# A change to a kernel

A Trainium2 kernel in raw Bass. Each change is traced through the code before it is run; then its result is given, and at the end why.

## The inputs

From the reference program:

~~~python
D_MODEL = 1024
BATCH = 1
SEQ = 256
DEPTH = 2
D_MIX = D_MODEL
N_MIXERS = 4
D_GROUP = D_MIX // N_MIXERS
MLA_HEADS = 4
MLA_Q_RANK = D_MODEL // 4
MLA_KV_RANK = D_MODEL // 8
MLA_NOPE = 64
MLA_ROPE = 32
MLA_V = D_GROUP // MLA_HEADS
ROPE_THETA = 10000.0
CONV_WIDTH = 3
CONV_CH = D_GROUP
POOL_WINDOWS = (2, 4, 8, 16)
POOL_GROUPS = len(POOL_WINDOWS)
POOL_CH = D_GROUP // POOL_GROUPS
SWA_HEADS = 4
SWA_KV_HEADS = 2
SWA_HEAD_DIM = D_GROUP // SWA_HEADS
SWA_WINDOW = 128
BLOCK = 128
D_FF = -(-8 * D_MODEL // (3 * 256)) * 256
RMS_EPS = 1e-6
IN_SPLITS = (MLA_Q_RANK, MLA_KV_RANK, MLA_ROPE,
             CONV_CH, CONV_CH, CONV_CH,
             D_GROUP,
             SWA_HEADS * SWA_HEAD_DIM,
             SWA_KV_HEADS * SWA_HEAD_DIM,
             SWA_KV_HEADS * SWA_HEAD_DIM)
D_IN = sum(IN_SPLITS)
CHUNK = 64
SSD_HEAD_DIM = 64
SSD_WIDTH = D_MODEL // 2
SSD_HEADS = SSD_WIDTH // SSD_HEAD_DIM
SSD_GROUPS = 2
SSD_HPG = SSD_HEADS // SSD_GROUPS
TOP_K = 2
def setup_inputs(seed=0):
    out = dict(first_inputs(seed))
    for name, value in second_inputs(seed + 1).items():
        if name != "x":
            out[name + "_2"] = value
    return out
def setup_inputs(seed=0):
    import zlib
    import numpy as np
    out = dict(_drawn_inputs(seed))
    spreads = {}
    factors = {'ssd_conv_b_2': 4.088,
     'ssd_norm_g_2': 4.958,
     'rwkv_w2_2': 4.193,
     'rwkv_a0_2': 4.867,
     'rwkv_ln_g_2': 22.036,
     'rwkv_ln_b_2': 8.0,
     'gla_b_a_2': 5.821,
     'gla_norm_g_2': 8.0,
     'moe_b_rg_2': 22.44,
     'moe_b_re_2': 5.044}
    for name, (base, spread) in spreads.items():
        noise = np.random.default_rng([zlib.crc32(name.encode()), seed]).standard_normal(out[name].shape)
        drawn = base * np.exp(spread * noise) if base else spread * noise
        out[name] = jnp.asarray(drawn.astype(out[name].dtype))
    for name, factor in factors.items():
        out[name] = (out[name] * factor).astype(out[name].dtype)
    return out
~~~

## The kernel

This version passes the check below. Parts that the changes do not touch are left out, as marked.

~~~python
from contextlib import ExitStack
import numpy as np
import concourse.bass as bass
from concourse import mybir
F32 = mybir.dt.float32
F32R = mybir.dt.float32r
BF16 = mybir.dt.bfloat16
ALU = mybir.AluOpType
ACT = mybir.ActivationFunctionType
AX = mybir.AxisListType
P = 128
D = 1024
S = 256
DT = D // P
SB = S // P
DEPTH = 2
# ... lines 17 to 19 left out
HEADS = 4
# ... lines 21 to 25 left out
FT = D_FF // P
# ... lines 27 to 30 left out
C = 32
NCH = S // C
CPB = P // C
IN2_TILES = 21
N_GA = 16
N_TOKM = 8 + 256
IN2_COLS = (IN2_TILES + 1) * P + N_TOKM
N_GROUPS, EPG, N_EXP, EFF = 4, 8, 32, 512
# ... lines 39 to 83 left out
    return np.ascontiguousarray(np.concatenate([np.asarray(m, np.float32) for _, m in parts], 1))
# ... lines 85 to 87 left out
class Chain:
    def __init__(self, eng, sem):
        self.eng, self.sem, self.n = eng, sem, 0
# ... lines 91 to 94 left out
class Stage:
    def __init__(self, nc, name):
        self.nc, self.name, self.ctx, self.sems = nc, name, ExitStack(), []
    def __enter__(self):
        return self
    def __exit__(self, *a):
        numbers = sorted(s.num for s in self.sems)
        at = 0
        while at < len(numbers):
            end = at + 1
            while end < len(numbers) and numbers[end] == numbers[end - 1] + 1:
                end += 1
            self.nc.sync.sem_clear(range(numbers[at], numbers[end - 1] + 1))
            at = end
        self.ctx.close()
    def sem(self, name):
        s = self.ctx.enter_context(self.nc.semaphore(f"{self.name}_{name}"))
        self.sems.append(s)
        return s
    def sb(self, name, shape, dt=F32, **kw):
        return self.ctx.enter_context(self.nc.sbuf_tensor(f"{self.name}_{name}", shape, dt, **kw))
    def ps(self, name, shape, dt=F32):
        return self.ctx.enter_context(self.nc.psum_tensor(f"{self.name}_{name}", shape, dt))
# ... lines 118 to 120 left out
def norm_engines(k, st, x, out, gain, eps, bias=None, tag="n", sq=None, tmp=None, psum=None):
    ln = bias is not None
    if sq is None:
        sq = st.sb(tag + "_sq", [P, DT, S]) if ln or out is x else out
    if tmp is None:
        tmp = [st.sb(tag + "_" + n, [P, S]) for n in ("lnv", "rstd", "mean")[:3 if ln else 2]]
    lnv, rstd, mean = tmp if ln else (*tmp, None)
# ... lines 128 to 133 left out
    sums = st.sem(tag + "_sums")
# ... lines 135 to 194 left out
class Stream:
    def __init__(self, st, tag, sizes, slots, split_slots=2):
        self.sizes, self.slots, self.n2 = sizes, slots, split_slots
        n = max(sizes)
        self.raw = st.sb(tag + "_raw", [P, slots, n])
        self.high = st.sb(tag + "_high", [P, split_slots, n], F32R)
        self.low = st.sb(tag + "_low", [P, split_slots, n], F32R)
        self.loaded = [st.sem(f"{tag}_loaded{i}") for i in range(slots)]
        self.rounded = st.sem(tag + "_rounded")
        self.split = st.sem(tag + "_split")
        self.used = st.sem(tag + "_used")
# ... lines 206 to 219 left out
    def rest(self, dve, i):
# ... lines 221 to 229 left out
def product3(pe, out, stationary, moving, n, split=None):
    (sh, sl), (mh, ml) = stationary, moving
    for kk in range(n):
        if split is not None:
            pe.wait_ge(split, kk + 1)
        pe.matmul(out, sh(kk), mh(kk), start=kk == 0, stop=False)
        pe.matmul(out, sh(kk), ml(kk), start=False, stop=False)
        ins = pe.matmul(out, sl(kk), mh(kk), start=False, stop=kk == n - 1)
    return ins
class Halves:
    def __init__(self, st, tag, n):
        self.high = st.sb(tag + "_high", [P, n, S], F32R)
        self.low = st.sb(tag + "_low", [P, n, S], F32R)
        self.rounded = st.sem(tag + "_rounded")
        self.split = st.sem(tag + "_split")
        self.n = n
# ... lines 246 to 250 left out
    def rest(self, dve, src, step=1):
# ... lines 252 to 261 left out
class Kit:
    def __init__(self, nc, ctx):
        self.nc = nc
        self.x = ctx.enter_context(nc.sbuf_tensor("x_resid", [P, DT, S], F32))
        self.const = ctx.enter_context(nc.sbuf_tensor("const", [P, N_KEPT], F32))
        self.eps_sb = ctx.enter_context(nc.sbuf_tensor("eps_sb", [P, 5], F32))
        self.zero = ctx.enter_context(nc.sbuf_tensor("zero_bank", [P, 512], BF16))
        self.fin_g = ctx.enter_context(nc.sbuf_tensor("fin_g", [P, DT], F32))
        self.ln = ctx.enter_context(nc.sbuf_tensor("ln_gains", [P, DEPTH + 1, 2 * DT], F32))
        self.gains_loaded = ctx.enter_context(nc.semaphore("gains_loaded"))
        self.constants_set = ctx.enter_context(nc.semaphore("constants_set"))
        self.eps = {RMS_EPS: self.eps_sb[:, 0:1], LN_EPS: self.eps_sb[:, 1:2], 64e-5: self.eps_sb[:, 2:3],
                    1e-12: self.eps_sb[:, 3:4], 1.0: self.eps_sb[:, 4:5]}
# ... lines 275 to 280 left out
W_HALF = DT * P
# ... lines 282 to 295 left out
class Ring(Stage):
    SLOTS = 4
    def __init__(self, nc, dram):
        super().__init__(nc, "ring")
        self.dram = dram
        self.raw = self.sb("raw", [P, self.SLOTS, W_UNIT])
        self.high = self.sb("high", [P, AHEAD, W_HALF], F32R)
        self.low = self.sb("low", [P, AHEAD, W_HALF], F32R)
        self.loaded = [self.sem(f"loaded{i}") for i in range(self.SLOTS)]
        self.rounded = self.sem("rounded")
        self.split = self.sem("split")
        self.used = self.sem("used")
        self.issued = 0
    def load_while_split(self, sp, splits, most=N_ALL1):
# ... lines 310 to 326 left out
    def rest(self, dve, n):
# ... lines 328 to 336 left out
class First(Stage):
    def __init__(self, nc, a):
        super().__init__(nc, "first")
        self.vecs = self.sb("vecs", [P, DEPTH, N_V1])
        self.const1 = self.sb("const1", [P, N_CONST - N_KEPT])
        self.both = self.sb("x_split", [P, 2, DT, S], F32R)
        self.high, self.low = self.both[:, 0], self.both[:, 1]
        self.sq = self.sb("sq", [P, DT, S])
        self.lnv = self.sb("lnv", [P, S])
        self.rstd = self.sb("rstd", [P, S])
        self.x_loaded = [self.sem(f"x_loaded{i}") for i in range(2)]
        self.vec_loaded = self.sem("vec_loaded")
        self.ones_loaded = self.sem("ones_loaded")
        self.const_loaded = self.sem("const_loaded")
# ... lines 351 to 368 left out
class PreNorm:
    def __init__(self, k, st, f, gain, bank, first):
        self.k, self.f, self.gain, self.bank, self.first = k, f, gain, bank, first
        self.rounded = st.sem("x_rounded")
        self.split = st.sem("x_split")
        self.squares = st.sem("squares")
        self.sums = st.sem("sums")
        self.ln_done = st.sem("ln_done")
        self.rstd_ready = st.sem("rstd_ready")
# ... lines 378 to 396 left out
    def rest(self, dve):
# ... lines 398 to 405 left out
    def sum(self, pe):
        if self.first:
            pe.wait_ge(self.f.ones_loaded, 16)
        for t in range(DT):
            pe.wait_ge(self.squares, t + 1)
            ins = pe.matmul(self.bank[:, 0:S], self.k.c("ones"), self.f.sq[:, t], start=t == 0, stop=t == DT - 1)
        ins.then_inc(self.sums, 1)
# ... lines 413 to 416 left out
def one_tile(pe, out, w, f, split=None):
    for kk in range(DT):
# ... lines 419 to 424 left out
def wide_tile(pe, bank, w, f, split=None):
    out = bank.rearrange("p (a s) -> p a s", a=2)
    for kk in range(DT):
# ... lines 428 to 436 left out
def stage_mix1(nc, k, f, ring, zero, L, a):
    with Stage(nc, f"mix{L}") as st:
        base = L * N_LAYER1
        first = L == 0
        vecs = f.vecs[:, L]
# ... lines 442 to 448 left out
        g_lnv = st.sb("g_lnv", [P, 4, S])
        g_rstd = st.sb("g_rstd", [P, 4, S])
# ... lines 451 to 470 left out
        rot, sq, ct = prob[:, 0], f.sq, s16[:, :, 16:]
# ... lines 472 to 490 left out
        with nc.Block() as block:
            @block.sync
            def _(sp):
# ... lines 494 to 500 left out
            def _(gp):
# ... lines 502 to 530 left out
            def _(dve):
# ... lines 532 to 655 left out
            def _(act):
# ... lines 657 to 682 left out
                def group(i):
# ... lines 684 to 688 left out
                    high, _ = split_y(i)
# ... lines 690 to 760 left out
            def _(pe):
# ... lines 762 to 820 left out
                def output(j):
# ... lines 822 to 902 left out
def stage_ffn1(nc, k, f, ring, zero, L):
    with Stage(nc, f"ffn{L}") as st:
# ... lines 905 to 908 left out
        gu = st.sb("gu", [P, 2, 2, S])
# ... lines 910 to 917 left out
        with nc.Block() as block:
            @block.sync
            def _(sp):
                ring.load_while_split(sp, base + len(order) + AHEAD - LATE)
            @block.vector
            def _(dve):
# ... lines 924 to 927 left out
                for n, (what, i) in enumerate(order):
                    if what == "up":
# ... lines 930 to 932 left out
                        dve.tensor_tensor(gu[:, i % 2], parts[:, :, 0], gu_low[:, i % 2], ALU.add).then_inc(summed, 1)
# ... lines 934 to 936 left out
                        dve.tensor_tensor(gu[:, i % 2], gu[:, i % 2], bc(f.rstd[:], 2, 1), ALU.mult).then_inc(scaled, 1)
                    if n < len(order) - LATE:
                        ring.rest(dve, base + n + AHEAD)
                    if what == "up":
# ... lines 941 to 943 left out
                        dve.tensor_tensor(sig[:, i % 2], sig[:, i % 2], gu[:, i % 2, 1], ALU.mult).then_inc(act_ready, 1)
# ... lines 945 to 954 left out
            def _(act):
# ... lines 956 to 959 left out
                for n, (what, i) in enumerate(order):
# ... lines 961 to 968 left out
                    if what == "up":
# ... lines 970 to 972 left out
                        act.activation(sig[:, i % 2], gu[:, i % 2, 0], ACT.Sigmoid).then_inc(sig_ready, 1)
# ... lines 974 to 976 left out
            def _(pe):
# ... lines 978 to 997 left out
def stage_norm(nc, k, name, gain, bias, eps, store=None):
    with Stage(nc, name) as st:
# ... lines 1000 to 1002 left out
        with nc.Block() as block:
            @block.sync
            def _(sp):
# ... lines 1006 to 1013 left out
            def _(dve):
# ... lines 1015 to 1017 left out
            def _(act):
# ... lines 1019 to 1021 left out
            def _(pe):
                n_pe(pe)
class Units:
    def __init__(self, st, tag, sizes, slots, split_slots, plain):
        self.sizes, self.slots, self.n2, self.plain = sizes, slots, split_slots, plain
        n = max(sizes)
        self.raw = st.sb(tag + "_raw", [P, slots, n])
        if plain < len(sizes):
            self.high = st.sb(tag + "_high", [P, split_slots, n], F32R)
            self.low = st.sb(tag + "_low", [P, split_slots, n], F32R)
        self.loaded = [st.sem(f"{tag}_loaded{i}") for i in range(slots)]
        self.rounded = st.sem(tag + "_rounded")
        self.split = st.sem(tag + "_split")
        self.used = st.sem(tag + "_used")
    def load(self, sp, i, src):
# ... lines 1037 to 1039 left out
        elif last >= self.plain:
            sp.wait_ge(self.split, last - self.plain + 1)
# ... lines 1042 to 1053 left out
    def rest(self, dve, i):
# ... lines 1055 to 1057 left out
        dve.tensor_tensor(self.low[:, i % self.n2, 0:self.sizes[i]], self.raw_of(i),
                          self.high[:, i % self.n2, 0:self.sizes[i]], ALU.subtract).then_inc(self.split, 1)
# ... lines 1060 to 1063 left out
    def ready(self, pe, i):
        if i < self.plain:
            self.landed(pe, i)
        else:
            pe.wait_ge(self.split, i - self.plain + 1)
# ... lines 1069 to 1071 left out
UNIT_SIZES = [DT * P] * 18 + [DT * N_TOKM // 2] * 2 + [DT * P] * 4
def stage_mix2(nc, k, L, w_dram, v_dram, lr_dram, wa2_dram, vecs, b, y):
    with Stage(nc, f"mixers{L}") as st:
        split_x = N_PLAIN < N_UNITS
        if split_x:
            xs = Halves(st, "xs", DT)
        w = Units(st, "w", UNIT_SIZES, 4, 4, N_PLAIN)
        gb = k.ln[:, L]
        wa2 = st.sb("wa2", [N_GA, P])
# ... lines 1081 to 1109 stand in the diff
        W = [W0, W12[:, 0], W12[:, 1]]
        Q = wa[:].rearrange("p a s -> p (a s)").rearrange("p (j n c) -> p j n c", j=CPB, n=NP)
        EE = mN[:, 0].rearrange("p i u c -> p (i u c)").rearrange("p (j n c) -> p j n c", j=CPB, n=NP)
        St = ex[:, 1:3].rearrange("p e a s -> p (e a s)").rearrange("p (n a c) -> p n a c", n=NCH, a=2)
        Rp, yy, sq = rk, t2, kk
        sz = tok[:, 0:2].rearrange("p i b f -> p (i b f)").rearrange("p (t s) -> p t s", t=4)
        A_, B_, K_, R_ = range(4)
        (vec_loaded, wa_loaded, copied, tokm_copied, shifted_done, dve_step, act_step) = [st.sem(n) for n in (
            "vec_loaded wa_loaded copied tokm_copied shifted_done dve_step act_step").split()]
# ... lines 1119 to 1158 left out
        with nc.Block() as block:
            @block.sync
            def _(sp):
# ... lines 1162 to 1172 left out
            def _(dve):
# ... lines 1174 to 1199 left out
                def inverse(j):
# ... lines 1201 to 1203 left out
                    dve.tensor_tensor(flat(mX[:]), flat(mX[:]), ps[:, 5, 0:U * C2], ALU.add).then_inc(inv_updated, 1)
# ... lines 1205 to 1212 left out
                def after(u):
                    if u in (LOW, K0, R1):
                        shift(u)
                    elif u == K1:
# ... lines 1217 to 1221 left out
                        dve.tensor_tensor(t1[:], kk[:], kk[:], ALU.mult).then_inc(kksq_ready, 1)
                        dve.wait_ge(sig_ready, 1)
                        ch.link(dve.tensor_tensor_scan(flat(cum[:]), k.c("keep"), flat(wa[:, 0:2]), 0.0, ALU.mult, ALU.add))
                        dve.tensor_tensor(t2[:], cum[:], wa[:, 0:2], ALU.subtract).then_inc(sums_ready, 1)
                    elif u == R0:
# ... lines 1227 to 1235 left out
                        dve.scalar_tensor_tensor(F[:, A_], kk[:], -1.0, ex[:, 2], ALU.mult, ALU.mult).then_inc(F_ready, 1)
                        ch.link(ins)
                        dve.wait_ge(exps_ready, 2)
                        dve.tensor_tensor(F[:, B_], rk[:], ex[:, 1], ALU.mult).then_inc(F_ready, 1)
                        dve.scalar_tensor_tensor(k_, t1[:], 1.0, k_, ALU.add, ALU.mult).then_inc(k_ready, 1)
                    elif u == V0:
# ... lines 1242 to 1245 left out
                        dve.tensor_tensor(mX[:], mN[:, 0, 1], bc(k.c("id64"), U, 1), ALU.add).then_inc(x_ready, 1)
# ... lines 1247 to 1249 left out
                        dve.tensor_tensor(F[:, K_], k_, ex[:, 1], ALU.mult).then_inc(F_ready, 1)
                    elif u == V1_:
# ... lines 1252 to 1255 left out
                        dve.tensor_tensor(F[:, R_], r_, ex[:, 0], ALU.mult).then_inc(F_ready, 1)
# ... lines 1257 to 1261 left out
                    elif u == GQ:
# ... lines 1263 to 1266 left out
                        dve.tensor_tensor(x2[:], x2[:], x1[:], ALU.max).then_inc(abs_ready, 1)
# ... lines 1268 to 1278 left out
                    elif u == GG1:
# ... lines 1280 to 1285 left out
                        dve.tensor_tensor_scan(gcum[:], k.c("keep")[:, 0:S], x1[:], 0.0, ALU.mult, ALU.add).then_inc(cums_ready, 1)
                    elif u == X0:
                        dve.wait_ge(qe_done, 1)
                        dve.tensor_tensor(Q, ps[:, 0:4, 0:NP * 64].rearrange("p j (n c) -> p j n c", n=NP),
                                          bc(bc(k.c("id64"), NP, 1), CPB, 1), ALU.add).then_inc(q_ready, 1)
# ... lines 1291 to 1294 left out
                        dve.tensor_copy(St[:, 1], EE[:, 0].rearrange("p (a b) c -> p a b c", a=2)[:, :, 0]).then_inc(state_ready, 1)
                    elif u == X0 + 1:
                        dve.wait_ge(rp_done, 2)
                        dve.tensor_tensor(by_half(Rp[:]), by_half(F[:, R_]),
                                          ps[:, 2:2 + HPB, 0:NP * C2].rearrange("p q (n c) -> p q n c", n=NP), ALU.add).then_inc(rp_ready, 1)
# ... lines 1300 to 1305 left out
                    elif u == X0 + 3:
# ... lines 1307 to 1311 left out
                        dve.tensor_tensor(v_, v_, gg[:], ALU.mult).then_inc(vb_ready, 1)
                        state(3)
                    elif u == X0 + 4:
                        state(4)
                        dve.wait_ge(vb_ready, 1)
                        for t in range(2):
                            dve.tensor_scalar(gg[:, t], gg[:, t], vec("ln_g", t), None, ALU.mult).then_inc(vb_ready, 1)
# ... lines 1319 to 1367 left out
            def _(act):
# ... lines 1369 to 1468 left out
            def _(pe):
# ... lines 1470 to 1582 left out
                def after(u):
# ... lines 1584 to 1591 left out
                    elif u == R0:
                        pe.wait_ge(kksq_ready, 1)
                        heads64(3, t1, ones64).then_inc(low_done, 1)
# ... lines 1595 to 1610 left out
                    elif u == GQ:
# ... lines 1612 to 1616 left out
                        pe.matmul(ps[:, 2, 0:S], wa2[:], b.ga[0:N_GA, :], start=True, stop=True).then_inc(g_done, 1)
# ... lines 1618 to 1625 left out
                    elif u == GG0:
# ... lines 1627 to 1629 left out
                        through(3, mM[:, 0], heads(tok[:, 3])).then_inc(mv_done, 1)
                        pe.wait_ge(bonus_ready, 2)
                        heads64(2, t1, ones64).then_inc(bonus_done, 1)
                    elif u == GG1:
# ... lines 1634 to 1636 left out
                        through(5, mX, heads(tok[:, A_])).then_inc(w_done, 1)
# ... lines 1638 to 1647 left out
                    elif u == X0 + 5:
                        state(NCH - 1).then_inc(inter_done, 1)
# ... lines 1650 to 1652 left out
                    elif u == TOKB:
                        pe.wait_ge(sq_ready, 1)
                        heads64(3, sq, ones64).then_inc(var_done, 1)
# ... lines 1656 to 1664 left out
                for u in range(N_UNITS):
                    w.ready(pe, u)
                    if u == N_PLAIN:
                        pe.wait_ge(xs.split, DT)
                    x = [k.x] if u < N_PLAIN else [xs.high, xs.low]
                    if u in (TOKA, TOKB):
# ... lines 1671 to 1675 left out
                        for blk in range(SB):
                            for i in range(half):
                                ins = products_of(u, ps[:, 4 + blk, 0:N_TOKM], [a[:, :, blk * P:(blk + 1) * P] for a in x], ws,
# ... lines 1679 to 1687 left out
                                states_and_ends(range(0, NP // 2))
                            if kc == DT // 2 and X0 + 2 < u < TOKA:
                                state(2 * (u - X0 - 2))
                            ins = products_of(u, ps[:, bank(u), 0:S], x, ws, kc, kc, False)
                    ins.then_inc(w.used, 1)
                    after(u)
# ... lines 1694 to 1717 stand in the diff
        w_loaded, gla_ready, ssd_ready, out_done = [st.sem(n) for n in "w_loaded gla_ready ssd_ready out_done".split()]
        acc = [ps[:, 0], ps[:, 1], psD[:, 0], psD[:, 1]]
        (dve_step, act_step, G_ready, cb_done, cb_masked, xT_done,
         xd_ready, decay_done, E_ready, M_ready, y_done, squares, sums, rstd_ready) = [st.sem(n) for n in (
             "dve_step act_step G_ready cb_done cb_masked xT_done "
             "xd_ready decay_done E_ready M_ready y_done squares sums rstd_ready").split()]
        (k_done, k_copied, score_done, score_masked, e_done, states_ready, o_done, o_copied, g_squares, g_sums,
         g_rstd_ready) = [st.sem(n) for n in (
             "k_done k_copied score_done score_masked e_done states_ready o_done o_copied g_squares g_sums "
             "g_rstd_ready").split()]
        vec = lambda n, i=0: vecs[:, V2[n][0] + i:V2[n][0] + i + 1]
        vecn = lambda n: vecs[:, V2[n][0]:V2[n][0] + V2[n][1]]
        vtok = b.tokm[:, :, 8:8 + 256]
# ... lines 1731 to 1733 left out
        with nc.Block() as block:
            @block.sync
            def _(sp):
                unit = 2 * DT * P
                for i in range(4):
                    sp.dma_start(w_out[:, i].rearrange("p m k c -> p (m k c)"),
                                 w_dram[bass.ds(L, 1), :, i * unit:(i + 1) * unit].rearrange("a p n -> (a p) n"))\
# ... lines 1741 to 1746 stand in the diff
                def masked_decay(h):
                    dve.wait_ge(E_ready, h + 1)
                    if h >= 2:
                        dve.wait_ge(y_done, h - 1)
                    dve.tensor_tensor(M[:, h % 2], E[:, h % 2], cb[:, h // 4], ALU.mult).then_inc(M_ready, 1)
                def state(c):
                    return dve.scalar_tensor_tensor(St[:, c + 1], St[:, c], el[:, C * c + C - 1:C * c + C],
                                                    EE[:, c % CPB, c // CPB], ALU.mult, ALU.add)
                dve.wait_ge(cb_done, 1)
                for g in range(2):
                    ins = dve.tensor_tensor(cb[:, g], psA[:, g, 0:3 * P], k.c("le3"), ALU.mult)
                ins.then_inc(cb_masked, 1)
                for h in range(8):
                    for blk in range(SB):
                        dve.tensor_scalar(G[:, blk, h], k.c("gt"), dta[:, blk, h:h + 1], None, ALU.mult)\
                            .then_inc(G_ready, 1)
                dve.wait_ge(score_done, 1)
                dve.tensor_tensor(sT[:], ps[:, 0:4, 0:SB * P].rearrange("p h (b c) -> p h b c", b=SB),
                                  bc(bc(k.c("cu_incl"), SB, 1), HEADS, 1), ALU.mult).then_inc(score_masked, 1)
# ... lines 1766 to 1784 left out
                state(NCH - 2).then_inc(states_ready, 1)
# ... lines 1786 to 1788 left out
                dve.wait_ge(o_copied, 1)
                psI = ps[:, 1].rearrange("p (a s) -> p a s", a=2)
                ch.link(dve.tensor_tensor(o[:, :, C:], o[:, :, C:], psI[:, :, C:], ALU.add))
                dve.tensor_tensor(g_sq[:], o[:], o[:], ALU.mult).then_inc(g_squares, 1)
                masked_decay(6)
                masked_decay(7)
                dve.wait_ge(y_done, 8)
# ... lines 1796 to 1799 left out
                dve.tensor_tensor(sq[:], yh, yh, ALU.mult).then_inc(squares, 1)
# ... lines 1801 to 1804 left out
                dve.tensor_tensor(y[:, 6:8], o[:], b.g_sg[:], ALU.mult).then_inc(gla_ready, 1)
                dve.wait_ge(rstd_ready, 1)
                for t in range(4):
                    dve.scalar_tensor_tensor(y[:, t], y[:, t], vec("ssd_norm", t), rstd[:, t // 2], ALU.mult, ALU.mult)\
                        .then_inc(ssd_ready, 1)
# ... lines 1810 to 1814 left out
            def _(act):
                ch = Chain(act, act_step)
                def decay_exp(h):
                    act.wait_ge(decay_done, h + 1)
                    if h >= 2:
                        act.wait_ge(M_ready, h - 1)
                    act.activation(E[:, h % 2], psD[:, h % 2, 0:3 * P], ACT.Exp).then_inc(E_ready, 1)
                act.wait_ge(k_done, 1)
                act.activation(flat(ktok[:]), psD[:, 0, 0:SB * P], ACT.Copy).then_inc(k_copied, 1)
                for h in range(6):
                    decay_exp(h)
                act.wait_ge(o_done, 1)
                act.activation(flat(o[:]), ps[:, 0], ACT.Copy).then_inc(o_copied, 1)
                decay_exp(6)
                decay_exp(7)
                act.wait_ge(g_sums, 1)
                ch.link(act.activation(flat(g_lnv[:]), ps[:, 2], ACT.Ln, bias=k.eps[RMS_EPS], scale=1.0 / 64))
                act.activation(g_rstd[:], g_lnv[:], ACT.Exp, scale=-0.5).then_inc(g_rstd_ready, 1)
                act.wait_ge(sums, 1)
                ch.link(act.activation(flat(lnv[:]), ps[:, 3], ACT.Ln, bias=k.eps[RMS_EPS], scale=1.0 / 256))
                act.activation(rstd[:], lnv[:], ACT.Exp, scale=-0.5).then_inc(rstd_ready, 1)
            @block.tensor
            def _(pe):
                def decay(h):
# ... lines 1839 to 1845 left out
                    pe.matmul(d[:, 2 * P:3 * P], G[:, 1, h], le3[:, 0:P], start=True, stop=True).then_inc(decay_done, 1)
                def head(h):
# ... lines 1848 to 1850 left out
                    pe.matmul(psYt[rows, t, P:S], xd[:, 1, h], M[:, h % 2, S:S + P], start=False, stop=True)\
                        .then_inc(y_done, 1)
# ... lines 1853 to 1898 left out
                ins.then_inc(o_done, 1)
# ... lines 1900 to 1904 left out
                ins.then_inc(g_sums, 1)
                def output(kcs, pairs=range(4), first=False, last=False):
                    for i in pairs:
                        for m in range(2):
                            for kc in kcs:
                                ins = pe.matmul(acc[i][:, m * S:(m + 1) * S], w_out[:, i, m, kc], y[:, kc],
                                                start=first and m == 0 and kc == kcs[0], stop=last and m == 1 and kc == kcs[-1])
# ... lines 1912 to 1915 left out
                output(RWKV, range(2), first=True)
                pe.wait_ge(squares, 1)
                for g in range(2):
                    for t in range(2):
                        ins = pe.matmul(ps[:, 3, g * S:(g + 1) * S], k.c("ones"), sq[:, 2 * g + t],
                                        start=t == 0, stop=t == 1)
                ins.then_inc(sums, 1)
                output(RWKV, range(2, 4), first=True)
                pe.wait_ge(gla_ready, 1)
                output(GLA)
                pe.wait_ge(ssd_ready, 4)
                output(SSD, last=True)
class Buffers:
# ... lines 1929 to 1951 stand in the diff
    m = Routes()
    def sb(name, shape, dt=F32):
        return ctx.enter_context(nc.sbuf_tensor(name, shape, dt))
    m.slot = sb("slot", [P, SB, N_PASS])
    m.gate = sb("gate", [P, SB, N_PASS])
    m.over_expert = sb("over_expert", [P, N_OVER], I32)
    m.sums = sb("pass_sums", [P, 2, N_EXP])
    m.n_over = sb("n_over", [P, 1], I32)
    return m
PLACES = 3
TAIL = 5
class Parts(Stage):
    def __init__(self, nc, L, m):
# ... lines 1965 to 1981 stand in the diff
                     w[bass.ds(at, 1)].rearrange("a p (k g n) -> (a p) k g n", k=DT // 2, g=2))\
            .then_inc(loaded[place][half], 16)
    def load_gate_up(self, sp, at, place, loaded):
        for half in range(2):
            self.load_half(sp, at, place, loaded, half)
    def load_down(self, sp, at, place, loaded, into=None):
        sp.dma_start((self.d[place] if into is None else into)[:], self.down[bass.ds(at, 1)].rearrange("a p (t n) -> (a p) t n", t=4))\
            .then_inc(loaded[place], 16)
def stage_route(nc, k, L, vecs, w_dram, m, ew):
    with Stage(nc, f"route{L}") as st:
        C = 64
# ... lines 1993 to 1995 left out
        cb = st.sb("cb", [C, P])
        minus, lt, ones = [st.sb(n, [P, P], BF16) for n in ("minus", "lt", "ones")]
        lg = st.sb("lg", [P, SB, N_ROUTE])
        sq = st.sb("sq", [P, DT, S])
        one = st.sb("one", [P, 12, SB])
# ... lines 2001 to 2009 left out
        n_tmp = [st.sb("n_" + n, [P, S]) for n in ("lnv", "rstd", "mean")]
        rstd = n_tmp[1]
        n_vec, n_act, n_pe, normed = norm_engines(k, st, k.x, k.x, vecs[:, g1:g1 + DT], LN_EPS, vecs[:, b1:b1 + DT], sq=sq,
                                                  tmp=n_tmp)
        (w_loaded, w_cleared, consts_ready, dve_step, wg_ready, cb_done, cb_copied, xT_done, logits_read, lgT_ready, lg_done,
         hi_ready, mid_ready, less_hi, less_mid, gexp_pre, gexp_ready, eexp_pre, eexp_ready, assigned, ranked) = [
             st.sem(n) for n in (
                 "w_loaded w_cleared consts_ready dve_step wg_ready cb_done cb_copied xT_done logits_read lgT_ready lg_done "
                 "hi_ready mid_ready less_hi less_mid gexp_pre gexp_ready eexp_pre eexp_ready assigned ranked").split()]
        b0 = V2["b_route"][0]
        G4, OH, GX, GE = range(4)
        x4 = ps[:].rearrange("p (b q) n -> p b (q n)", b=SB)
        psg = psr[:, 2 * P:2 * P + SB * N_ROUTE].rearrange("p (b c) -> p b c", b=SB)
        with nc.Block() as block:
# ... lines 2024 to 2032 stand in the diff
                link = ch.link
                def one_hot(dst, key, x, mx, n):
                    link(dve.tensor_tensor(key, x, bc(mx, n, 2), ALU.is_equal))
                    link(dve.tensor_tensor(key, key, bc(k.c("rank")[:, 0:n], SB, 1), ALU.mult))
                    link(dve.reduce_max(one[:, 11], key, AX.X))
                    link(dve.tensor_tensor(dst, key, bc(one[:, 11], n, 2), ALU.is_equal))
# ... lines 2039 to 2042 left out
                def scaled_weights():
                    dve.wait_ge(w_loaded, 16)
                    dve.wait_ge(w_cleared, 1)
                    dve.tensor_tensor(wg[:], w[:], bc(vecs[:, g1:g1 + DT], C, 2), ALU.mult).then_inc(wg_ready, 1)
                dve.memset(w[:, :, N_ROUTE:], 0.0).then_inc(w_cleared, 1)
                n_vec(dve, ch, scaled_weights, constants, logits_read)
                dve.tensor_tensor(lgT[:], psl[0:C, 0:S], rstd[0:C], ALU.mult).then_inc(lgT_ready, 1)
                dve.wait_ge(lg_done, 1)
                link(dve.tensor_tensor(lg[:], psg, bc(vecs[:, b0:b0 + N_ROUTE], SB, 1), ALU.add))
                gl = lg[:, :, 0:N_GROUPS]
                link(dve.reduce_max(one[:, 0], gl, AX.X))
                one_hot(grp[:, OH], grp[:, G4], gl, one[:, 0], N_GROUPS)
                dve.tensor_tensor(grp[:, GX], gl, bc(one[:, 0], N_GROUPS, 2), ALU.subtract).then_inc(gexp_pre, 1)
# ... lines 2056 to 2064 left out
                dve.tensor_tensor(one[:, 3], one[:, 2], one[:, 1], ALU.subtract).then_inc(eexp_pre, 1)
# ... lines 2066 to 2101 left out
            def _(act):
                def copy_cb():
                    act.wait_ge(cb_done, 1)
                    act.activation(cb[:], psl[0:C, S:S + P], ACT.Copy).then_inc(cb_copied, 1)
# ... lines 2106 to 2114 left out
                act.activation(one[:, 6], one[:, 3], ACT.Exp).then_inc(eexp_ready, 1)
# ... lines 2116 to 2120 left out
            def _(pe):
# ... lines 2122 to 2141 left out
                for kk in range(DT):
                    pe.matmul(psl[0:C, 0:S], wg[:, kk], k.x[:, kk], start=kk == 0, stop=kk == DT - 1).then_inc(logits_read, 1)
# ... lines 2144 to 2161 left out
                pe.matmul(psr[:, 2 * N_EXP:3 * N_EXP], ones[:], A[:, 1], start=False, stop=True).then_inc(ranked, 1)
                pe.wait_ge(mid_ready, 1)
                transposed(0, less_mid, (0, 1))
def stage_plan(nc, k, L, m):
    with Stage(nc, f"plan{L}") as st:
# ... lines 2167 to 2170 left out
        with nc.Block() as block:
            @block.vector
            def _(dve):
# ... lines 2174 to 2192 left out
def stage_experts(nc, k, L, m, ew, first, n, name, base_scale, step_at=0):
    with Stage(nc, name) as st:
# ... lines 2195 to 2216 left out
        if main:
            gu_loaded, d_loaded = ew.gu_loaded, ew.d_loaded
        else:
            gu_loaded = [[st.sem(f"gu_loaded{at}{half}") for half in range(2)] for at in range(PLACES)]
            d_loaded = [st.sem(f"d_loaded{at}") for at in range(PLACES + 1)]
        (dve_step, sel_ready, gates_taken, gathered, xc_ready, half_done, gu_done, sig_ready, h_ready, selT_done, selT_ready,
         hT_done, hT_ready, down_done, gate_ready, yc_rounded, yc_ready, scattered, parts_step, y_done) = [st.sem(s) for s in (
# ... lines 2224 to 2230 left out
        with nc.Block() as block:
            @block.sync
            def _(sp):
# ... lines 2234 to 2237 left out
                def down(e, place):
                    ew.load_down(sp, expert(e), place, d_loaded, wd[place])
                def load(e, par, gu, d, is_first, is_last):
# ... lines 2241 to 2247 left out
                    sp.wait_ge(half_done, e - (PLACES - 1))
                    at = expert(e)
                    ew.load_half(sp, at, gu[0], gu_loaded, 0)
                    sp.wait_ge(gu_done, e - (PLACES - 1))
# ... lines 2252 to 2255 left out
                    if last:
                        sp.wait_ge(down_done, e - PLACES)
                        down(e, d[0])
                    else:
                        sp.wait_ge(down_done, e - (PLACES - 1))
# ... lines 2261 to 2263 left out
            def _(dve):
# ... lines 2265 to 2307 left out
                for i in range(4):
                    dve.wait_ge(y_done, i + 1)
                    dve.scalar_tensor_tensor(xf[:, i], xf[:, i], base_scale, psY[:, i], ALU.mult, ALU.add)
            @block.scalar
            def _(act):
# ... lines 2313 to 2335 left out
            def _(pe):
# ... lines 2337 to 2353 left out
                def step(e, par, gu, d, is_first, is_last):
# ... lines 2355 to 2357 left out
                    for kk in range(DT):
                        if kk % (DT // 2) == 0:
                            pe.wait_ge(gu_loaded[gu[0]][kk // (DT // 2)], 16 * gu[1] + 16)
# ... lines 2361 to 2384 left out
                    pe.wait_ge(d_loaded[d[0]], 16 * d[1] + 16)
# ... lines 2386 to 2399 left out
                for i in range(4):
                    pe.matmul(psY[:, i], zero[:, 0:P], zero[:], start=False, stop=True).then_inc(y_done, 1)
def program(nc, a, out):
    with ExitStack() as whole:
        k = Kit(nc, whole)
        with Ring(nc, a["w1"]) as ring, First(nc, a) as f:
            k.const1 = f.const1
            for L in range(DEPTH):
                stage_mix1(nc, k, f, ring, k.zero, L, a)
                stage_ffn1(nc, k, f, ring, k.zero, L)
        stage_norm(nc, k, "final_norm", k.fin_g, None, RMS_EPS)
        vecs = whole.enter_context(nc.sbuf_tensor("vecs2", [P, N_V2], F32))
# ... lines 2412 to 2424 stand in the diff
                with nc.If(n_over > 0):
                    stage_plan(nc, k, L, m)
                    with nc.Fori(0, N_OVER) as i:
                        stage_experts(nc, k, L, m, ew, N_EXP, 1, f"further{L}", 1.0, i)
                        nc.all_engine_barrier()
                with nc.Else():
# ... lines 2431 to 2433 left out
def feat_cols(a):
    return np.swapaxes(a.reshape(*a.shape[:-1], -1, P), -1, -2)
def rows_to_all(a):
    return np.broadcast_to(a[:, None, :], (a.shape[0], P, a.shape[1]))
def tiles_kc(w, cols):
    L, K, _ = w.shape
    parts = [np.transpose(w[:, :, c].reshape(L, K // P, P, len(c)), (0, 2, 1, 3)).reshape(L, P, -1) for c in cols]
    return np.ascontiguousarray(np.concatenate(parts, 2))
def lay_out1(i):
# ... lines 2443 to 2453 left out
    L = DEPTH
# ... lines 2455 to 2458 left out
    gu = np.stack([gate.reshape(L, DT, P, FT, P), up.reshape(L, DT, P, FT, P)], 0)
    gu = np.transpose(gu, (1, 4, 0, 3, 2, 5)).reshape(L, FT, 2, P, W_HALF)
    w_in = np.transpose(tiles_kc(i["w_in"], cols).reshape(L, P, N_PROJ1, W_HALF), (0, 2, 1, 3))
    w_o = i["w_o"].reshape(L, DT, P, W_HALF)[:, [2 * g + j for g in G_ORDER1 for j in range(2)]]
    down = i["w_down"].reshape(L, FT, P, W_HALF)
# ... lines 2464 to 2478 left out
def experts_to_partitions(i):
    L, E = DEPTH, N_EXP
    gu = np.stack([i["moe_w_gate"], i["moe_w_up"]], 3).reshape(L, E, 2, DT // 2, P, 2 * EFF)
    gu = np.transpose(gu, (2, 0, 1, 4, 3, 5)).reshape(2, L, E, P, -1)
    down = np.transpose(i["moe_w_down"].reshape(L, E, EFF // P, P, D), (0, 1, 3, 2, 4)).reshape(L, E, P, -1)
# ... lines 2484 to 2490 left out
    L = DEPTH
# ... lines 2492 to 2511 left out
def kernel(**inputs):
# ... lines 2513 to 2517 left out
    second = {n[:-2]: v for n, v in given.items() if n.endswith("_2")}
# ... lines 2519 to 2530 left out
~~~

## The check

Each version is built for the chip and then run in the instruction-level simulator with its race detector on. The run must end, and the outputs must be finite and agree with the reference within bounds. A version can fail by a data race, a semaphore race, a deadlock, NaN or inf, wrong values, a read of memory that it has not written, or a refusal by the build. The simulator fills memory that was never written with NaN and refuses most reads of bytes that still belong to an earlier tile.

## Change 1, to the kernel above

~~~diff
--- before.py
+++ after.py
@@ -1081,29 +1081,15 @@
         ps = st.ps("ps", [P, 8, 512])
         ps_ = b.shifted
         lact = st.sb("lact", [P, S])
-        wa = st.sb("wa", [P, 4, S])
-        gg = st.sb("gg", [P, 2, S])
-        cum = st.sb("cum", [P, 2, S])
-        ex = st.sb("ex", [P, 3, 2, S])
-        kk = st.sb("kk", [P, 2, S])
-        t1 = st.sb("t1", [P, 2, S])
-        t2 = st.sb("t2", [P, 2, S])
-        rk = st.sb("rk", [P, 2, S])
-        rw_F = st.sb("rw_F", [P, 4 * 2 * S])
-        tok = st.sb("tok", [P, 4, SB, 256])
         NP = 2 * SB
         U = 2 * NP
         C2, HPB = 2 * C, CPB // 2
-        mN = st.sb("mN", [P, 2, 2, U, C2])
-        mX = st.sb("mX", [P, U, C2])
-        mM = st.sb("mM", [P, 3, U, C2])
         W12 = st.sb("W12", [P, 2, SB, HEADS, 64])
-        lnv = st.sb("lnv", [P, 2, S])
         rstd = st.sb("rstd", [P, 2, S])
-        x1 = st.sb("x1", [P, S])
-        x2 = st.sb("x2", [P, S])
         gcum = st.sb("gcum", [P, S])
         en = st.sb("en", [P, S])
+        wa, gg, cum, ex, kk, t1, t2, rk, rw_F, tok, mN, mX, mM, lnv, x1, x2 = [b.mixers[n] for n in (
+            "wa gg cum ex kk t1 t2 rk rw_F tok mN mX mM lnv x1 x2").split()]
         rw = rw_F[:, 0:7 * (S + 1)].rearrange("p (c s) -> p c s", c=7)
         F = rw_F[:].rearrange("p (a t s) -> p a t s", a=4, t=2)
         W0 = cum[:].rearrange("p a s -> p (a s)").rearrange("p (b h c) -> p b h c", b=SB, h=HEADS)
@@ -1694,24 +1680,10 @@
 def stage_ssd_gla_output(nc, k, L, vecs, b, y, w_dram, ew):
     with Stage(nc, f"ssd_gla{L}") as st:
         cx, dt, dta, qt, kt, el = b.cx, b.dt, b.dta, b.qt, b.kt, b.el
-        G = st.sb("G", [P, SB, 8, P])
-        xd = st.sb("xd", [P, SB, 8, 64])
-        cb = st.sb("cb", [P, 2, 3 * P])
-        E = st.sb("E", [P, 2, 3 * P])
-        M = st.sb("M", [P, 2, 3 * P])
-        sq = st.sb("sq", [P, 4, S])
-        lnv = st.sb("lnv", [P, 2, S])
-        rstd = st.sb("rstd", [P, 2, S])
+        (G, xd, cb, E, M, sq, lnv, rstd, ktok, sT, EE, St, o, g_sq, g_lnv, g_rstd) = [b.output[n] for n in (
+            "G xd cb E M sq lnv rstd ktok sT EE St o g_sq g_lnv g_rstd").split()]
         psA = st.ps("psA", [P, 2, 512])
         psD = st.ps("psD", [P, 2, 512])
-        ktok = st.sb("ktok", [P, SB, P])
-        sT = st.sb("sT", [P, HEADS, SB, P])
-        EE = st.sb("EE", [P, CPB, SB, 256])
-        St = st.sb("St", [P, NCH, 256])
-        o = st.sb("o", [P, 2, S])
-        g_sq = st.sb("g_sq", [P, 2, S])
-        g_lnv = st.sb("g_lnv", [P, 2, S])
-        g_rstd = st.sb("g_rstd", [P, 2, S])
         ps = st.ps("ps", [P, 4, 512])
         w_out = st.sb("w_out", [P, 4, 2, DT, P])
         RWKV, GLA, SSD = (4, 5), (6, 7), (0, 1, 2, 3)
@@ -1741,6 +1713,17 @@
                         .then_inc(w_loaded, 16)
                 ew.load_gate_up(sp, L * N_EXP, 0, ew.gu_loaded)
                 ew.load_down(sp, L * N_EXP, 0, ew.d_loaded)
+                sp.wait_ge(o_done, 1)
+                sp.wait_ge(o_copied, 1)
+                sp.wait_ge(decay_done, 8)
+                ew.load_gate_up(sp, L * N_EXP + 1, 1, ew.gu_loaded)
+                sp.wait_ge(y_done, 8)
+                ew.load_down(sp, L * N_EXP + 1, 1, ew.d_loaded)
+                sp.wait_ge(g_sums, 1)
+                sp.wait_ge(sums, 1)
+                ew.load_gate_up(sp, L * N_EXP + 2, 2, ew.gu_loaded)
+                sp.wait_ge(ssd_ready, 4)
+                ew.load_down(sp, L * N_EXP + 2, 2, ew.d_loaded)
             @block.vector
             def _(dve):
                 ch = Chain(dve, dve_step)
@@ -1929,23 +1912,49 @@
     pass
 def make_buffers(nc, ctx, L, vecs):
     b = Buffers()
-    b.vecs = vecs
+    b.vecs, b.mixers, b.output = vecs, {}, {}
+    with ExitStack() as shared:
+        def sb(name, shape, into=shared):
+            return into.enter_context(nc.sbuf_tensor(f"{name}_{L}", shape, F32))
+        def room(name, n, mixers, output):
+            for tag, into, buffers in (("mixers", b.mixers, mixers), ("ssd_gla", b.output, output)):
+                with ExitStack() as one:
+                    for what, shape in buffers.items():
+                        into[what] = sb(f"{tag}_{what}", shape, one)
+                assert sum(int(np.prod(shape[1:])) for shape in buffers.values()) <= n
+            sb(name, [P, n])
+        room("room0", 7424, dict(rw_F=[P, 8 * S], tok=[P, 4, SB, 256], mN=[P, 2, 2, 8, 64], mX=[P, 8, 64], gg=[P, 2, S],
+                                 x1=[P, S]),
+             dict(G=[P, SB, 8, P], EE=[P, CPB, SB, 256], St=[P, NCH, 256], sT=[P, HEADS, SB, P], ktok=[P, SB, P]))
+        b.el, b.qt, b.kt = [sb(n, [P, S]) for n in ("el2", "qt2", "kt2")]
+        room("room1", 3328, dict(mM=[P, 3, 8, 64], ex=[P, 3, 2, S], x2=[P, S]),
+             dict(cb=[P, 2, 3 * P], E=[P, 2, 3 * P], M=[P, 2, 3 * P], xd=[P, SB, 8, 64]))
+        b.tokm = sb("tokm2", [P, SB, N_TOKM])
+        sb("room2", [P, 4096 - 3328 - SB * N_TOKM])
+        b.shifted = sb("shifted2", [P, 7, S])
+        b.xbc = sb("xbc2", [P, 6, S + 3])
+        b.cx = sb("cx2", [P, 6, S])
+        b.gl = sb("gl2", [P, 4, S])
+        b.ga = sb("ga2", [P, S])
+        b.lrw = sb("lrw2", [P, 256])
+        room("room3", 1536, dict(t1=[P, 2, S], t2=[P, 2, S], rk=[P, 2, S]), dict(sq=[P, 4, S], g_sq=[P, 2, S]))
+        sb("room4", [P, 8192 - 19 * S - 6 * 3 - 1536 - 256])
+        b.z = sb("z2", [P, 4, S])
+        b.g_sg = sb("g_sg2", [P, 2, S])
+        room("room5", 2560, dict(cum=[P, 2, S], kk=[P, 2, S], wa=[P, 4, S], lnv=[P, 2, S]),
+             {n: [P, 2, S] for n in ("lnv", "rstd", "g_lnv", "g_rstd", "o")})
+    b.places = Stage(nc, f"places{L}")
+    b.gu, b.d = [], []
+    for i in range(1, PLACES):
+        b.gu.append(b.places.sb(f"gu{i}", [P, DT, 2, EFF]))
+        b.d.append(b.places.sb(f"d{i}", [P, 4, D]))
+    return b
+def more_buffers(nc, ctx, L, b):
     def sb(name, shape):
         return ctx.enter_context(nc.sbuf_tensor(f"{name}_{L}", shape, F32))
     b.y = sb("y2", [P, DT, S])
-    b.z = sb("z2", [P, 4, S])
-    b.xbc = sb("xbc2", [P, 6, S + 3])
-    b.cx = sb("cx2", [P, 6, S])
-    b.shifted = sb("shifted2", [P, 7, S])
-    b.gl = sb("gl2", [P, 4, S])
-    b.ga = sb("ga2", [P, S])
-    b.tokm = sb("tokm2", [P, SB, N_TOKM])
-    b.lrw = sb("lrw2", [P, 256])
-    b.el, b.qt, b.kt = [sb(n, [P, S]) for n in ("el2", "qt2", "kt2")]
-    b.g_sg = sb("g_sg2", [P, 2, S])
     b.dt, b.dta, b.tmp = [sb(n, [P, SB, 8]) for n in ("dt2", "dta2", "tmp2")]
     b.ea = sb("ea2", [P, 8])
-    return b
 class Routes:
     pass
 def make_routes(nc, ctx):
@@ -1965,17 +1974,13 @@
         super().__init__(nc, f"parts{L}")
         m.parts = self.sb("x", [P, 3, SB, D], BF16)
 class ExpertWeights(Stage):
-    def __init__(self, nc, L, first, second, down):
+    def __init__(self, nc, L, first, second, down, b):
         super().__init__(nc, f"weights{L}")
         self.L, self.gate_up, self.down = L, (first, second), down
-        self.gu = [self.sb("gu0", [P, DT, 2, EFF], side="right")]
-        self.d = [self.sb("d0", [P, 4, D], side="right")]
+        self.gu = [self.sb("gu0", [P, DT, 2, EFF], side="right")] + b.gu
+        self.d = [self.sb("d0", [P, 4, D], side="right")] + b.d
         self.gu_loaded = [[self.sem(f"gu_loaded{at}{half}") for half in range(2)] for at in range(PLACES)]
         self.d_loaded = [self.sem(f"d_loaded{at}") for at in range(PLACES + 1)]
-    def add_places(self, rest):
-        for i in range(1, PLACES):
-            self.gu.append(rest.sb(f"gu{i}", [P, DT, 2, EFF]))
-            self.d.append(rest.sb(f"d{i}", [P, 4, D]))
     def load_half(self, sp, at, place, loaded, half):
         w = self.gate_up[half]
         sp.dma_start(self.gu[place][:, half * DT // 2:(half + 1) * DT // 2],
@@ -2024,9 +2029,6 @@
             @block.sync
             def _(sp):
                 sp.dma_start(w[:, :, 0:N_ROUTE], w_dram[bass.ds(L, 1)].rearrange("a p (k c) -> (a p) k c", k=DT)).then_inc(w_loaded, 16)
-                for e in range(1, PLACES):
-                    ew.load_gate_up(sp, L * N_EXP + e, e, ew.gu_loaded)
-                    ew.load_down(sp, L * N_EXP + e, e, ew.d_loaded)
             @block.vector
             def _(dve):
                 ch = Chain(dve, dve_step)
@@ -2412,13 +2414,14 @@
         m = make_routes(nc, whole)
         for L in range(DEPTH):
             with ExitStack() as layer:
+                b = make_buffers(nc, layer, L, vecs)
+                layer.enter_context(b.places)
                 with ExitStack() as mixers:
-                    b = make_buffers(nc, mixers, L, vecs)
+                    more_buffers(nc, mixers, L, b)
                     stage_mix2(nc, k, L, a["w_in2"], a["vec2"], a["lr2"], a["wa2"], vecs, b, b.y)
-                    ew = layer.enter_context(ExpertWeights(nc, L, a["moe_gate"], a["moe_up"], a["moe_down"]))
+                    ew = layer.enter_context(ExpertWeights(nc, L, a["moe_gate"], a["moe_up"], a["moe_down"], b))
                     stage_ssd_gla_output(nc, k, L, vecs, b, b.y, a["w_out"], ew)
                 layer.enter_context(Parts(nc, L, m))
-                ew.add_places(layer.enter_context(Stage(nc, f"places{L}")))
                 stage_route(nc, k, L, vecs, a["w_route"], m, ew)
                 n_over = nc.values_load(m.n_over[0:1, 0:1], min_val=0, max_val=N_OVER)
                 stage_experts(nc, k, L, m, ew, 0, N_EXP, f"experts{L}", ALPHA)
~~~

### Trace

1. The diff, hunk by hunk.
   - `stage_mix2`: 16 private SBUF buffers become entries of `b.mixers`. `W12`, `rstd`, `gcum`, `en` stay private.
   - `stage_ssd_gla_output`: 16 private buffers become entries of `b.output`. `psA`, `psD`, `ps`, `w_out` stay.
   - Its sync block: loads of expert places 1 and 2 are added, behind waits on `o_done`, `o_copied`, `decay_done`, `y_done`, `g_sums`, `sums`, `ssd_ready`.
   - `make_buffers`: allocates rooms inside an ExitStack `shared`, releases them, then allocates `gu1`, `d1`, `gu2`, `d2` in `b.places`. `more_buffers` then allocates `y`, `dt`, `dta`, `tmp`, `ea`.
   - `ExpertWeights`: takes `b.gu`, `b.d`; `add_places` goes.
   - `stage_route`: the loads of places 1 and 2 go.
   - `program`: the new order of calls.

2. Names. `b.mixers` needs `wa gg cum ex kk t1 t2 rk rw_F tok mN mX mM lnv x1 x2`. room0 gives rw_F, tok, mN, mX, gg, x1. room1 gives mM, ex, x2. room3 gives t1, t2, rk. room5 gives cum, kk, wa, lnv. All 16 are present. `b.output` gets G, EE, St, sT, ktok; cb, E, M, xd; sq, g_sq; lnv, rstd, g_lnv, g_rstd, o: also 16. Shapes match with U = 8, C2 = 64, CPB = 4, NCH = 8. Closed.

3. Room sums in fp32 elements. room0 mixers: 2048 + 2048 + 2048 + 512 + 512 + 256 = 7424. Its output set: 2048 + 2048 + 2048 + 1024 + 256 = 7424. room1 mixers: 1536 + 1536 + 256 = 3328; output: 768·3 + 1024 = 3328. room3: 1536 both. room5: 512 + 512 + 1024 + 512 = 2560, and 5·512 = 2560. Every assert holds.

4. Offsets of the rooms, from the base of `make_buffers`, taking the stack order of the nested contexts. room0 0..7424, el/qt/kt to 8192, room1 to 11520, tokm (2·264 = 528) to 12048, room2 (4096 − 3328 − 528 = 240) to 12288. Then shifted 1792 to 14080, xbc 6·259 = 1554 to 15634, cx 1536 to 17170, gl 1024 to 18194, ga 256 to 18450, lrw 256 to 18706, room3 to 20242. room4 is `8192 - 19 * S - 6 * 3 - 1536 - 256` = 8192 − 4864 − 18 − 1536 − 256 = 1518, ending at 21760. z to 22784, g_sg to 23296, room5 to 25856.

5. Offsets of the places. gu1 is 8·2·512 = 8192: 0..8192. d1 is 4096: to 12288. gu2 to 20480. d2 to 24576. Does the shared region end where the places end? No: it ends at 25856, 1280 elements later. The 19 in room4 counts shifted 7, xbc 6 and cx 6 only; gl (4·S) and ga (S) are also inside that stretch, and 5·256 = 1280 is the difference.

6. What lies in 24576..25856? After `shared` closes, `b.places` takes 0..24576, and `more_buffers` allocates next: `b.y = sb("y2", [P, DT, S])` at 24576..26624. So y[0] is 24576..24832, y[1] to 25088, y[2] to 25344, y[3] to 25600, y[4] to 25856. Alignment padding of a few bytes after xbc (6216 bytes) would move this by tens of bytes, not by 5120.

7. Which handles alias y? In the mixers set: cum 23296..23808, kk to 24320, wa to 25344, lnv to 25856. wa and lnv overlap y[0..4]. In the output set: lnv to 23808, rstd to 24320, g_lnv to 24832, g_rstd to 25344, o to 25856. So g_lnv[1] is y[0], g_rstd is y[1..2], o[0] is y[3], o[1] is y[4].

8. Is the mixers overlap harmful in `stage_mix2`? y[4:6] holds the RWKV result, since the output stage reads it first as `RWKV = (4, 5)`. The writing lines are left out; wa and lnv feed earlier steps. Nothing printed shows damage there.

9. The output stage. y[4] is needed by `output(RWKV, range(2), first=True)`, whose matmuls read `y[:, kc]` with kc = 4. Before that ACT runs `act.activation(flat(o[:]), ps[:, 0], ACT.Copy).then_inc(o_copied, 1)` after `o_done`. The PE increments `o_done`, then `g_sums`, and only then starts `output(RWKV...)`. The ACT write of o[1] therefore lands on y[4] and destroys the first RWKV tile. DVE then adds psI to `o[:, :, C:]`, before `g_squares`. The values read by the projection are o, not RWKV's result.

10. Are those bytes also written while PE reads them? DVE issues `dve.tensor_tensor(y[:, 6:8], o[:], b.g_sg[:], ALU.mult)` after left-out lines 1801 to 1804. `g_rstd` must be applied somewhere before it, and o is the operand it normalises, so an in-place write of o by `g_rstd` is the natural content; those lines are not printed. Such a write follows `g_rstd_ready`, which follows `g_sums`. PE goes from `ins.then_inc(g_sums, 1)` to reading y[4] with no printed wait on that write in between. The next printed PE wait is on `squares`, which DVE raises before its normalising lines. No printed wait orders that DVE write of o[1] with the PE reads of y[4]: different engines, as the Trainium skill's architecture overview says, are ordered only by semaphores.

11. The other aliases. DVE writes y[0..3] after `rstd_ready`. g_lnv was read by ACT before `rstd_ready` in its queue; g_rstd and o are read by DVE earlier than those writes. PE reads y[0..3] only after `ssd_ready` 4. These do not bring a second fault.

12. The early loads, place 1. gu1 covers G, EE, St, sT, ktok, el, qt, kt. `decay_done` 8 covers the PE reads of G; `o_done` and `o_copied` follow the state chain through `states_ready`. d1 covers cb, E, M, xd, tokm: `y_done` 8 needs M_ready 8, which is raised by the last DVE read of E and cb, and every earlier PE read of xd and M precedes it. No fault seen.

13. Place 2. gu2 covers cx, sq, g_sq; `g_sums` and `sums` come after their PE reads. d2 at 20480..24576 covers z, g_sg, lnv, rstd and g_lnv[0]; `ssd_ready` 4 is raised by the last DVE instruction that reads rstd, after g_sg was read. The loads do not reach y. The new waits form no cycle: sync only waits on compute, and nothing in this stage waits on places 1 or 2.

14. Semaphores of the loads. `ew.gu_loaded` and `ew.d_loaded` for places 1 and 2 receive the same single increment of 16 as the removed route loads gave, so the 16·n thresholds in `stage_experts` keep their meaning. `ew` precedes the output stage in `program`. Closed.

15. Weighing. room4 is 1280 elements too long, so the tail of room5 lies on y. The loss of y[4] follows from printed lines on every schedule and gives wrong finite values by itself. The in-place scaling of o runs while PE reads y[4] with no semaphore between them, and a race detector stops there before outputs are compared. The forecast is a data race on o / y[4], with wrong values as the alternative if the hidden scaling writes elsewhere.

Verdict before the run: it fails with a data race (chance of passing: 4 in 100).

### Result

The version read memory that it had not written, or went out of bounds.

~~~text
RuntimeError: Attempt to read data for sbuf tensor y2_0 (id: 150) accessed memory that's potentially conflicting with
  - ssd_gla_o_0 (line 1918, 
~~~

## Trying a fix

Steps 5 to 7 and 9 found it: `y2_0` is `b.y`, and `ssd_gla_o_0` is the `o` of room5, created at line 1918. The message is cut after that line number. `room4` must subtract 24·S, so that room5 ends before `b.y`.

~~~diff
--- before.py
+++ after.py
@@ -1939,5 +1939,5 @@
         b.lrw = sb("lrw2", [P, 256])
         room("room3", 1536, dict(t1=[P, 2, S], t2=[P, 2, S], rk=[P, 2, S]), dict(sq=[P, 4, S], g_sq=[P, 2, S]))
-        sb("room4", [P, 8192 - 19 * S - 6 * 3 - 1536 - 256])
+        sb("room4", [P, 8192 - 24 * S - 6 * 4 - 1536 - 256])
         b.z = sb("z2", [P, 4, S])
         b.g_sg = sb("g_sg2", [P, 2, S])
~~~

room4 becomes 232 elements. Packed tightly, room5 ends at 24570; if allocation rounds the 6216 bytes of xbc to 6240, it ends at 24576, exactly where y starts. That is why `6 * 4` replaces `6 * 3`. The first elements of z may then lie under gu2, whose load waits for `sums`; likely z has been read by then. Coarser padding or an early load over a buffer read in left-out lines remains the risk. Chance of passing: 85 in 100.

The patched version passed the check.

The run confirms that a shorter `room4` suffices; on a chip the patched version was not run. The patch cures the overlap, adds no waits and keeps the early loads. It proves neither the padding nor that `z` has been read, which the forecast guesses from left-out lines. Each `room` assert still checks only its own set; a further assert could compare the end of `room5` with that of the places.

## Why change 1 failed

Most reads under one tensor's name are refused when the bytes hold a later write made under another's; the stated check supplies the rule. Before the change `b.y` came from its own live allocation and `o` from a private `st.sb`, so they shared nothing. With likely 32-byte padding the patched rooms fill 24576 elements exactly. A chip would be harmed (not run): ACT's copy into `o` destroys y[4], the first RWKV tile.

The trace in hindsight. Steps 5 to 9 reached the cause. Step 15 went wrong: "a race detector stops there before outputs are compared". It weighed a race only against wrong values and left aside the stated check that refuses reads of bytes belonging to another tile, although step 9 already had that event.

Step 15 also ranked step 10's race first, although step 10 rests on a write of `o` in lines not printed, called "natural content". The patched version lacks that alias, since `o` ends no later than `y` begins; no run shows whether the race would be reported.

Step 4 left out padding, and step 5's excess of 1280 would be 1288 with 32-byte padding. Step 7's match of o[0] with y[3] and o[1] with y[4] would then be off by 8 elements, which changes nothing decisive. Step 8's overlap of `wa` and `lnv` with y stays unsettled by the printed lines.

Step 11 is false where it finds no second fault. The printed instruction after `rstd_ready` reads `y[:, t]` in place, so y[0..3] must already hold the SSD result, written in lines not printed. ACT writes `g_lnv` and `g_rstd` onto bytes of y[0] to y[2], and with padding also the first 8 elements of y[3], after `g_sums` and before `rstd_ready` in its queue. Those writes and the SSD result likely share bytes while both are needed. So, likely, do `o[0]` and the SSD result in y[3], since `o` is still read for `y[:, 6:8]` after `squares`. The message does not show which read of y was refused. The same shortening of `room4` removes this overlap.

To carry over. When a change lays buffers over a released region with hand-counted fillers, add up every allocation, padding included, and compare its end with the next live tensor's start. If data written under one name is then read under another, weigh the checker's ownership refusal before a race.
